# GpSimd weight splitting: a separate add for the last eight columns of each chunk, with a new zero tile in the constants area

A Trainium2 kernel in raw Bass, reviewed for correctness before it was run.

## The reference

~~~python
import jax, jax.numpy as jnp
from jax import lax
import numpy as np
import math
D_MODEL = 1024
BATCH = 1
SEQ = 1024
DEPTH = 1
N_META = 16
GRID_W = 64
HEAD_DIM = 64
N_Q_HEADS = 8
N_KV_HEADS = 2
GQA_GROUP = N_Q_HEADS // N_KV_HEADS
ATTN_WIDTH = N_Q_HEADS * HEAD_DIM
KV_WIDTH = N_KV_HEADS * HEAD_DIM
FOURIER_GROUPS = 8
FOURIER_GROUP_DIM = 64
FOURIER_WIDTH = FOURIER_GROUPS * FOURIER_GROUP_DIM
MIX_WIDTH = FOURIER_WIDTH + ATTN_WIDTH
IN_WIDTH = 2 * FOURIER_WIDTH + ATTN_WIDTH + 2 * KV_WIDTH + ATTN_WIDTH
SPLIT_POINTS = (FOURIER_WIDTH, 2 * FOURIER_WIDTH, 2 * FOURIER_WIDTH + ATTN_WIDTH,
                2 * FOURIER_WIDTH + ATTN_WIDTH + KV_WIDTH,
                2 * FOURIER_WIDTH + ATTN_WIDTH + 2 * KV_WIDTH)
Q_BLOCK = 128
ROPE_THETA = 10000.0
AXIS_ROT_DIM = HEAD_DIM // 2
AXIS_N_FREQ = AXIS_ROT_DIM // 2
EPS = 1e-6
def rmsnorm(x, g):
    xf = x.astype(jnp.float32)
    y = xf * lax.rsqrt(jnp.mean(xf * xf, axis=-1, keepdims=True) + EPS)
    return (y * g.astype(jnp.float32)).astype(x.dtype)
def axial_rope_tables(n_tok):
    rows = n_tok // GRID_W
    j = jnp.arange(n_tok, dtype=jnp.int32)
    row = (j // GRID_W - rows // 2).astype(jnp.float32)
    col = (j % GRID_W - GRID_W // 2).astype(jnp.float32)
    freqs = 1.0 / (ROPE_THETA ** (jnp.arange(AXIS_N_FREQ, dtype=jnp.float32) * 2.0 / AXIS_ROT_DIM))
    ang = jnp.concatenate([row[:, None] * freqs, col[:, None] * freqs], axis=-1)
    ang = jnp.concatenate([jnp.zeros((N_META, HEAD_DIM // 2), jnp.float32), ang], axis=0)
    return jnp.cos(ang), jnp.sin(ang)
def apply_rope(x, cos, sin):
    b, h, l, d = x.shape
    xf = x.astype(jnp.float32).reshape(b, h, l, d // 2, 2)
    x0, x1 = xf[..., 0], xf[..., 1]
    out = jnp.stack([x0 * cos - x1 * sin, x0 * sin + x1 * cos], axis=-1)
    return out.reshape(b, h, l, d).astype(x.dtype)
def gqa_block(q_blk, k, v):
    s = jnp.einsum('bkgqd,bksd->bkgqs', q_blk, k).astype(jnp.float32) * (HEAD_DIM ** -0.5)
    p = jax.nn.softmax(s, axis=-1)
    return jnp.einsum('bkgqs,bksd->bkgqd', p.astype(v.dtype), v)
def fourier_branch(f_in, w_fmix, b_fmix):
    b, l, _ = f_in.shape
    f = f_in.reshape(b, l, FOURIER_GROUPS, FOURIER_GROUP_DIM).astype(jnp.float32)
    fr = jnp.real(jnp.fft.fftn(f, axes=(1, 3), norm='ortho')).astype(f_in.dtype)
    out = jnp.einsum('blgc,gcd->blgd', fr, w_fmix) + b_fmix
    return out.reshape(b, l, FOURIER_WIDTH)
def attention_branch(q, k, v, q_g, k_g, cos, sin, n_tok):
    b, l, _ = q.shape
    q = q.reshape(b, l, N_Q_HEADS, HEAD_DIM).transpose(0, 2, 1, 3)
    k = k.reshape(b, l, N_KV_HEADS, HEAD_DIM).transpose(0, 2, 1, 3)
    v = v.reshape(b, l, N_KV_HEADS, HEAD_DIM).transpose(0, 2, 1, 3)
    q = apply_rope(rmsnorm(q, q_g), cos, sin)
    k = apply_rope(rmsnorm(k, k_g), cos, sin)
    q = q.reshape(b, N_KV_HEADS, GQA_GROUP, l, HEAD_DIM)
    out_meta = gqa_block(q[:, :, :, :N_META], k, v)
    n_blk = n_tok // Q_BLOCK
    q_real = q[:, :, :, N_META:].reshape(b, N_KV_HEADS, GQA_GROUP, n_blk, Q_BLOCK, HEAD_DIM)
    q_real = q_real.transpose(3, 0, 1, 2, 4, 5)
    out_real = lax.map(lambda qb: gqa_block(qb, k, v), q_real)
    out_real = out_real.transpose(1, 2, 3, 0, 4, 5).reshape(b, N_KV_HEADS, GQA_GROUP, n_tok, HEAD_DIM)
    out = jnp.concatenate([out_meta, out_real], axis=3).reshape(b, N_Q_HEADS, l, HEAD_DIM)
    return out.transpose(0, 2, 1, 3).reshape(b, l, ATTN_WIDTH)
def first_inputs(seed: int = 0) -> dict:
    key = jax.random.key(seed)
    ks = jax.random.split(key, 10)
    f32 = jnp.float32
    x = jax.random.normal(ks[0], (BATCH, SEQ, D_MODEL), f32)
    meta_tokens = jax.random.normal(ks[1], (N_META, D_MODEL), f32)
    norm_g = 1.0 + 0.05 * jax.random.normal(ks[2], (DEPTH, D_MODEL), f32)
    w_in = jax.random.normal(ks[3], (DEPTH, D_MODEL, IN_WIDTH), f32) * D_MODEL ** -0.5
    w_fmix = jax.random.normal(ks[4], (DEPTH, FOURIER_GROUPS, FOURIER_GROUP_DIM, FOURIER_GROUP_DIM), f32) * FOURIER_GROUP_DIM ** -0.5
    b_fmix = 0.02 * jax.random.normal(ks[5], (DEPTH, FOURIER_GROUPS, FOURIER_GROUP_DIM), f32)
    q_norm_g = 1.0 + 0.05 * jax.random.normal(ks[6], (DEPTH, HEAD_DIM), f32)
    k_norm_g = 1.0 + 0.05 * jax.random.normal(ks[7], (DEPTH, HEAD_DIM), f32)
    w_out = jax.random.normal(ks[8], (DEPTH, MIX_WIDTH, D_MODEL), f32) * MIX_WIDTH ** -0.5
    final_g = 1.0 + 0.05 * jax.random.normal(ks[9], (D_MODEL,), f32)
    return {"x": x, "meta_tokens": meta_tokens, "norm_g": norm_g, "w_in": w_in,
            "w_fmix": w_fmix, "b_fmix": b_fmix, "q_norm_g": q_norm_g, "k_norm_g": k_norm_g,
            "w_out": w_out, "final_g": final_g}
def first_block(x, meta_tokens, norm_g, w_in, w_fmix, b_fmix, q_norm_g, k_norm_g, w_out, final_g):
    b, n_tok, d = x.shape
    cos, sin = axial_rope_tables(n_tok)
    meta = jnp.broadcast_to(meta_tokens.astype(x.dtype)[None], (b, N_META, d))
    h = jnp.concatenate([meta, x], axis=1)
    for i in range(DEPTH):
        u = rmsnorm(h, norm_g[i])
        proj = jnp.einsum('bld,de->ble', u, w_in[i])
        f_in, f_gate, q, k, v, a_gate = jnp.split(proj, SPLIT_POINTS, axis=-1)
        f_out = fourier_branch(f_in, w_fmix[i], b_fmix[i]) * jax.nn.silu(f_gate)
        a_out = attention_branch(q, k, v, q_norm_g[i], k_norm_g[i], cos, sin, n_tok) * jax.nn.silu(a_gate)
        mixed = jnp.concatenate([f_out, a_out], axis=-1)
        h = h + jnp.einsum('ble,ed->bld', mixed, w_out[i])
    h = rmsnorm(h, final_g)
    return h[:, N_META:]
ATT_HEADS = 8
ATT_WIDTH = ATT_HEADS * HEAD_DIM
CONV_GROUPS = 8
CONV_WIDTH = D_MODEL - ATT_WIDTH
CONV_K = 3
FFN_CONV_K = 3
D_FF = 2816
RMS_EPS = 1e-6
IN_COLS = 3 * ATT_WIDTH + 3 * CONV_WIDTH + 2 * D_MODEL
IN_SPLITS = (ATT_WIDTH, 2 * ATT_WIDTH, 3 * ATT_WIDTH,
             3 * ATT_WIDTH + CONV_WIDTH, 3 * ATT_WIDTH + 2 * CONV_WIDTH,
             3 * ATT_WIDTH + 3 * CONV_WIDTH, 3 * ATT_WIDTH + 3 * CONV_WIDTH + D_MODEL)
def rms_norm(x, g):
    xf = x.astype(jnp.float32)
    var = jnp.mean(xf * xf, axis=-1, keepdims=True)
    return (xf * lax.rsqrt(var + RMS_EPS) * g.astype(jnp.float32)).astype(x.dtype)
def causal_dwconv(u, w):
    kw = w.shape[0]
    s = u.shape[1]
    up = jnp.pad(u, ((0, 0), (kw - 1, 0), (0, 0)))
    y = up[:, 0:s, :] * w[0]
    for i in range(1, kw):
        y = y + up[:, i:i + s, :] * w[i]
    return y
def stick_breaking_attention(q, k, v):
    _, _, s, dh = q.shape
    scale = 1.0 / math.sqrt(dh)
    outs = []
    for blk in range(s // Q_BLOCK):
        t0 = blk * Q_BLOCK
        t1 = t0 + Q_BLOCK
        qb = q[:, :, t0:t1]
        kb = k[:, :, :t1]
        vb = v[:, :, :t1]
        z = jnp.einsum("bhqd,bhkd->bhqk", qb, kb).astype(jnp.float32) * scale
        t_idx = t0 + jnp.arange(Q_BLOCK)[:, None]
        s_idx = jnp.arange(t1)[None, :]
        strict = s_idx < t_idx
        log_keep = jnp.where(strict, jax.nn.log_sigmoid(-z), 0.0)
        later = lax.cumsum(log_keep, axis=3, reverse=True) - log_keep
        w = jnp.where(strict, jnp.exp(jax.nn.log_sigmoid(z) + later), 0.0)
        outs.append(jnp.einsum("bhqk,bhkd->bhqd", w, vb.astype(jnp.float32)))
    return jnp.concatenate(outs, axis=2).astype(q.dtype)
def second_inputs(seed: int = 0) -> dict:
    key = jax.random.key(seed)
    ks = jax.random.split(key, 14)
    f32 = jnp.float32
    def nrm(k, shape, fan_in):
        return jax.random.normal(k, shape, f32) * (fan_in ** -0.5)
    def gain(k):
        return 1.0 + 0.05 * jax.random.normal(k, (DEPTH, D_MODEL), f32)
    return {
        "x": jax.random.normal(ks[0], (BATCH, SEQ, D_MODEL), f32),
        "norm_mix_pre": gain(ks[1]),
        "w_in": nrm(ks[2], (DEPTH, D_MODEL, IN_COLS), D_MODEL),
        "conv_mix_w": nrm(ks[3], (DEPTH, CONV_K, CONV_WIDTH), CONV_K),
        "w_att_branch": nrm(ks[4], (DEPTH, ATT_WIDTH, D_MODEL), ATT_WIDTH),
        "w_conv_branch": nrm(ks[5], (DEPTH, CONV_WIDTH, D_MODEL), CONV_WIDTH),
        "w_out": nrm(ks[6], (DEPTH, D_MODEL, D_MODEL), D_MODEL),
        "norm_mix_post": gain(ks[7]),
        "norm_ffn_pre": gain(ks[8]),
        "w_up": nrm(ks[9], (DEPTH, D_MODEL, 2 * D_FF), D_MODEL),
        "conv_ffn_w": nrm(ks[10], (DEPTH, FFN_CONV_K, 2 * D_FF), FFN_CONV_K),
        "w_down": nrm(ks[11], (DEPTH, D_FF, D_MODEL), D_FF),
        "norm_ffn_post": gain(ks[12]),
    }
def second_block(x, norm_mix_pre, w_in, conv_mix_w, w_att_branch, w_conv_branch, w_out,
              norm_mix_post, norm_ffn_pre, w_up, conv_ffn_w, w_down, norm_ffn_post):
    b, s, _ = x.shape
    for l in range(DEPTH):
        h = rms_norm(x, norm_mix_pre[l])
        proj = h @ w_in[l]
        q, k, v, cb, cc, cx, g_att, g_conv = jnp.split(proj, IN_SPLITS, axis=-1)
        def heads(t):
            return t.reshape(b, s, ATT_HEADS, HEAD_DIM).transpose(0, 2, 1, 3)
        o = stick_breaking_attention(heads(q), heads(k), heads(v))
        y_att = o.transpose(0, 2, 1, 3).reshape(b, s, ATT_WIDTH) @ w_att_branch[l]
        y_conv = (cb * causal_dwconv(cc * cx, conv_mix_w[l])) @ w_conv_branch[l]
        merged = jax.nn.sigmoid(g_att) * y_att + jax.nn.sigmoid(g_conv) * y_conv
        x = x + rms_norm(merged @ w_out[l], norm_mix_post[l])
        h = rms_norm(x, norm_ffn_pre[l])
        u = causal_dwconv(h @ w_up[l], conv_ffn_w[l])
        a, g = jnp.split(u, 2, axis=-1)
        f = (jax.nn.gelu(g, approximate=True) * a) @ w_down[l]
        x = x + rms_norm(f, norm_ffn_post[l])
    return x
def setup_inputs(seed=0):
    out = dict(first_inputs(seed))
    for name, value in second_inputs(seed + 1).items():
        if name != "x":
            out[name + "_2"] = value
    return out
def reference(
    x, meta_tokens, norm_g, w_in, w_fmix, b_fmix, q_norm_g, k_norm_g, w_out, final_g,
    norm_mix_pre_2, w_in_2, conv_mix_w_2, w_att_branch_2, w_conv_branch_2, w_out_2,
    norm_mix_post_2, norm_ffn_pre_2, w_up_2, conv_ffn_w_2, w_down_2, norm_ffn_post_2,
):
    x = first_block(
        x, meta_tokens, norm_g, w_in, w_fmix, b_fmix, q_norm_g, k_norm_g, w_out, final_g,
    )
    return second_block(
        x, norm_mix_pre_2, w_in_2, conv_mix_w_2, w_att_branch_2, w_conv_branch_2, w_out_2,
        norm_mix_post_2, norm_ffn_pre_2, w_up_2, conv_ffn_w_2, w_down_2, norm_ffn_post_2,
    )
_drawn_inputs = setup_inputs
def setup_inputs(seed=0):
    import zlib
    import numpy as np
    out = dict(_drawn_inputs(seed))
    spreads = {}
    factors = {'b_fmix': 4.271, 'q_norm_g': 8.0, 'k_norm_g': 8.0}
    for name, (base, spread) in spreads.items():
        noise = np.random.default_rng([zlib.crc32(name.encode()), seed]).standard_normal(out[name].shape)
        drawn = base * np.exp(spread * noise) if base else spread * noise
        out[name] = __import__('jax').numpy.asarray(drawn.astype(out[name].dtype))
    for name, factor in factors.items():
        out[name] = (out[name] * factor).astype(out[name].dtype)
    return out
~~~

## The kernel before

This version passed the check below.

Parts that the change does not touch are left out, as marked.

~~~python
from contextlib import ExitStack
import concourse.bass as bass
import numpy as np
from concourse import mybir
F32 = mybir.dt.float32
F32R = mybir.dt.float32r
ALU = mybir.AluOpType
ACT = mybir.ActivationFunctionType
AX = mybir.AxisListType.X
P = 128
D = 1024
KT = D // P
N_TOK = 1024
TT = N_TOK // P
META = 16
POS = N_TOK + META
EPS = 1e-6
DH = 64
HEADS = 8
KV_HEADS = 2
GROUP = HEADS // KV_HEADS
FW = 512
FOLD = POS // 2
FOLDS = 522
NF = 5
REST = {0: FOLD + 1 - 4 * P, 1: FOLD - 1 - 4 * P}
HALF = FOLD // 2
SLOT = 4 * HALF
WCH = 1024
KEYS = 1044
KPART = KEYS // 3
KTILES = 9
FF = 2816
FT = FF // P
NEG = -1.0e30
VROWS = FT * 2 + 4 + 4
GATE1 = 1792
C_FIN = 0
C_DFT = C_FIN + 4
C_FGATE = C_DFT + 4
C_KV = C_FGATE + 4
C_Q = C_KV + 2
C_AGATE = C_Q + 4
C_OUT = C_AGATE + 4
C_V2 = C_OUT + 8
C_QK2 = C_V2 + 4
C_CONV = C_QK2 + 8
C_MRG = C_CONV + 12
C_OUT2 = C_MRG + 24
C_UP = C_OUT2 + 8
C_DOWN = C_UP + 2 * FT
C_END = C_DOWN + 2 * FT
T_FIN = 0
T_DFT = T_FIN + 2 * NF
T_KV = T_DFT + 32
T_Q = T_KV + KTILES
T_OUT = T_Q + TT
T_V2 = T_OUT + 2 * TT
T_OUT2 = T_V2 + TT
U_FGATE = 0
U_AGATE = 4
U_QK2 = 8
U_CONV = 16
U_MRG = 28
U_UP = U_MRG + 32
N_U = 0
N_A1 = N_U + KTILES
N_A2 = N_A1 + KTILES
N_A3 = N_A2 + TT
N_A4 = N_A3 + TT
def tm_signals():
    groups = [(2 * NF, C_FIN + 4)]
    for h in range(2):
        groups += [(4, C_DFT + 2 * h + 1), (4, C_DFT + 2 * h + 2), (8, None)]
    groups += [(KTILES, C_KV + 2), (TT, C_Q + 4), (TT, C_OUT + 4), (TT, C_OUT + 8), (TT, C_V2 + 4),
               (TT, C_OUT2 + 4), (TT, C_OUT2 + 8)]
    out, count = [], 0
    for units, used in groups:
        for u in range(units):
            if used is not None and u == units - 1:
                out.append(("w_used", used))
            else:
                count += 1
                out.append(("tm_mm", count))
    return out
SEMS = """
w_staged0 w_staged1 w_hi w_split w_used tm_mm tm_free fm_free nt_in0 nt_in1 nt_xn nt_mm nt_hi nt_free
v_chain a_chain rs_ss rs_y consts vec_zero vec_in vec_t vec_done rope_in cw_zero cw_in cw_mm cw_hi cw_done
fold_sum fold_hi fold_done fpad tm_hi tail_in tail_hi tail_done ch_a ch_out
gate_exp gate_out gate_stored vv_set
pr_sq pr_rope pr_t pr_hi pr_done kv_khh kv_kll kv_vhi kdup
sc_mm sc_max sc_exp pt_mm pt_zero pt_hi pt_lo av_mm ag_in0 ag_in1 o_out o_hi o_lo
mf_in mf_hi mf_done op_in0 op_in1 gains_in x1_out x1_stored
st_a st_v z_mm z_l z_e z_w wt_mm wt_hi wt_lo av2_mm at_out ones_set
at_hi at_done cv_pad cv_cc cv_out cv_hi cv_done mg_exp mg_out mg_st0 mg_st1 mr_in0 mr_in1 mr_hi mr_done
gains2_in xr_in0 xr_in1 x2_out x2_stored
up_c up_s up_g up_f dn_hi dn_lo dn_ya dn_yv gains3_in xf_in0 xf_in1 f_out f_stored
""".split()
def two_block_kernel(nc, a, const, scratch, out):
    ctx = ExitStack()
    with ctx:
        S = {name: ctx.enter_context(nc.semaphore(name)) for name in SEMS}
        TM = tm_signals()
        base = (nc.sbuf_base + 63) // 64 * 64
        def at(name, shape, first, dt=F32):
            size = int(np.prod(shape[1:]))
            assert first + size <= TOP, (name, first + size, TOP)
            return nc.alloc_sbuf_tensor_at(name, shape, dt, offset=base + 4 * first)
        TOP = (nc.sbuf_top - base) // 4
        WS = at("w_staging", [P, 2, SLOT], 0)
        WR = at("w_ring", [P, 4, 2, SLOT], 2 * SLOT, F32R)
        c0 = 10 * SLOT
        IDENT = at("ident", [P, P], c0)
        VEC = at("vectors", [P, 3, VROWS], c0 + 128)
        SS = at("sumsq", [P, 16], c0 + 288)
        LN = at("ln", [P, 16], c0 + 304)
        YY = at("rsqrt_guess", [P, 16], c0 + 320)
        MM = at("mean", [P, 16], c0 + 336)
        YA = at("newton_a", [P, 16], c0 + 352)
        YB = at("newton_b", [P, 16], c0 + 368)
        RSTD = at("rstd", [P, 16], c0 + 384)
        RX = at("rstd_x", [P, 16], c0 + 400)
        MX = at("row_max", [P, 2], c0 + 416)
        NB = at("minus_max", [P, 2], c0 + 424)
        MASK = at("causal_masks", [P, 2, P], c0 + 432)
        c1 = c0 + 688
        ROPE = at("rope", [P, 4, KTILES, DH], c1)
        A0 = c1 + 4 * KTILES * DH
        R1 = A0
        R2 = A0 + 17408
        assert TOP - R2 >= 22400 - 64, TOP - R2
        XIN, XN, GB = {}, {}, {}
        for block_uses, first in (((N_U, N_A1), R2 + 10240), ((N_A2, N_A3, N_A4), R2 + 8192)):
            xin = at(f"xin{block_uses[0]}", [P, 2, D], first)
            xn = at(f"xn{block_uses[0]}", [P, 2, D], first + 2048)
            gain = at(f"gain{block_uses[0]}", [P, D], first + 4096)
            for use in block_uses:
                XIN[use], XN[use], GB[use] = xin, xn, gain
        UT = at("u_t", [P, KT, POS], R2)
        FSUM = at("fold_sum", [P, 2, FOLDS], R2 + 15360)
        AF = at("u_folded", [P, 2, KT, 2 * FOLDS - 2], R1, F32R)
        FC = at("f_in", [P, 2, 2, NF, FW], R2, F32R)
        DE = at("dft", [P, 2, 2, 4, HALF], R1, F32R)
        TAILR = at("dft_tail_raw", [P, 4, HALF], R2 + 10240)
        TAIL = at("dft_tail", [P, 2, 4, HALF], R2 + 11280, F32R)
        CWRAW = at("channel_raw", [P, 2, P], R2 + 19456)
        WBD = at("w_fmix_blocks", [P, 4, P], R2 + 19712)
        CW = at("channel_w", [P, 2, 2, 4, P], R2 + 20224, F32R)
        ROPER = at("rope_raw", [P, 2, KTILES, DH], R2 + 16416)
        GAINS = at("qk_gains", [P, 2, DH], R2 + 17568)
        VROW = at("vector_rows", [VROWS, 3, P], R2 + 17696)
        CHA = at("channel_a", [P, 2, HALF], R1 + 4160)
        FT1 = at("f_out", [P, 4, N_TOK], R2 + 15360)
        A1 = at("u", [P, 2, KT, POS], R1, F32R)
        GE = at("gate_e", [P, 2, N_TOK], R2 + 10240)
        QS = at("q_stack", [P, HEADS, N_TOK], R2, F32R)
        KHH = at("k_hi_hi", [P, KV_HEADS, KEYS], R2 + 8192, F32R)
        KLL = at("k_lo_lo", [P, KV_HEADS, KEYS], R2 + 10280, F32R)
        VV = at("v_hi_ones_lo", [P, KTILES, KV_HEADS, 3 * DH], R2 + 12368, F32R)
        T0 = R2 + 15824
        SQ = at("square", [P, 2, FW], T0)
        YN = at("normed", [P, FW], T0 + 1024)
        YC = at("times_cos", [P, FW], T0 + 1536)
        YS = at("times_sin", [P, FW], T0 + 2048)
        RQ = at("rotated", [P, 2, FW], T0 + 2560)
        GE2 = at("gate_e2", [P, 2, N_TOK], T0 + 3584)
        PR = at("probs", [P, 2, KEYS], T0)
        AG = at("a_gate", [P, 2, FW], T0 + 2088)
        RC = at("row_sum_inv", [DH, FW], T0 + 3112)
        OT = at("attended", [P, 2, FW], T0 + 3624)
        PT = at("probs_t", [P, 2, KTILES, 4 * P], R1, F32R)
        MIXA = at("mixed_a", [P, 2, 4, N_TOK], R1 + 9216, F32R)
        MFR = at("mixed_f_raw", [P, 4, N_TOK], R2)
        MIXF = at("mixed_f", [P, 2, 4, N_TOK], R1, F32R)
        H = at("h", [P, TT, D], R2)
        XR = at("x_again", [P, 2, FW], R2 + 13312)
        GF = at("final_gain", [P, D], R2 + 14336)
        JUNK = at("junk", [P, D], R2 + 15360)
        A2 = at("h2", [P, 2, KT, N_TOK], R1, F32R)
        V2 = at("v2", [P, 2, TT, FW], R2, F32R)
        QT = at("q2_t", [P, 4, N_TOK], R2 + 8192)
        KT2 = at("k2_t", [P, 4, N_TOK], R2 + 12288)
        AT = at("att_t", [P, 4, N_TOK], R2 + 16384)
        WT = at("stick_w_t", [P, 2, TT, 4 * P], R1, F32R)
# ... lines 185 to 187 left out
        ZL = at("softplus_part", [P, 2, N_TOK], R1 + 11264)
        ZS = at("softplus", [P, 2, N_TOK], R1 + 13312)
        ONES = at("ones", [P, N_TOK], R1 + 15360)
        ATS = at("att_split", [P, 2, 4, N_TOK], R2, F32R)
        CTS = at("conv_split", [P, 2, 4, N_TOK], R2 + 8192, F32R)
        CCB = at("cc", [P, N_TOK], R2 + 16384)
        PROD = at("cc_cx", [P, N_TOK + 2], R2 + 17408)
        CY = at("conv_y", [P, N_TOK], R2 + 18440)
        CO = at("conv_out", [P, N_TOK], R2 + 19464)
        MGE = at("merge_gates", [P, 2, N_TOK], R2 + 16384)
        MGO = at("merged", [P, 2, N_TOK], R2 + 18432)
        MRR = at("merged_raw", [P, 2, N_TOK], R2 + 16384)
        MR = at("merged_split", [P, 2, KT, N_TOK], R1, F32R)
        Y = at("mix_out", [P, TT, D], R2)
        GP = at("post_gain", [P, D], R2 + 13312)
        JUNK2 = at("junk2", [P, D], R2 + 14336)
        XRR = at("x1_again", [P, 2, D], R2 + 15360)
        UB = at("up_buf", [P, 3, N_TOK], c1)
        A4 = at("ffn_in", [P, 2, KT, N_TOK], c1 + 3072, F32R)
        FFT = at("ffn_mid", [P, FT, N_TOK], TOP - FT * N_TOK)
        FS = at("ffn_split", [P, 2, 2, FW], c1 + 3072, F32R)
        Y2 = at("ffn_out", [P, 4, D], c1 + 5120)
        XF = at("x2_again", [P, 2, D], c1 + 9216)
        GL = at("last_gain", [P, D], c1 + 11264)
        JUNK3 = at("junk3", [P, D], c1 + 12288)
        PB = ctx.enter_context(nc.psum_tensor("psum", [P, 8, 512], F32))
# ... lines 214 to 216 left out
            return PB[:, 2 * d:2 * d + 2, :].rearrange("p b (k n) -> p (b k) n", n=P)
        def tm_bank(n):
            return 4 + n % 4
        def slot(c):
            return WR[:, c % 4, 0, :], WR[:, c % 4, 1, :]
        def plain(r):
            return r.bitcast(F32)
        def tokens_of(u):
            return (META + P * u, P) if u < TT else (0, META)
        def folded(n):
            h, i = divmod(n, NF)
            return h, h * FOLDS + P * i, (P if i < 4 else REST[h])
        w_dram = weight_chunks(a, const)
        block = ctx.enter_context(nc.Block())
        @block.sync
        def _(sp):
            for c in range(C_UP):
                if c >= 2:
                    sp.wait_ge(S["w_split"], c - 1)
                width, parts = w_dram[c]
                for first, src in parts:
                    size = int(np.prod(src.shape[1:]))
                    dst = WS[:, c % 2, first:first + size]
                    if len(src.shape) == 3:
                        dst = dst.rearrange("p (k n) -> p k n", k=src.shape[1])
                    sp.dma_start(dst, src).then_inc(S[f"w_staged{c % 2}"], 16)
            up = a["w_up_2"][0].rearrange("(k p) n -> p k n", p=P)
            with sp.Fori(0, FT) as j:
                for s in range(2):
                    sp.wait_ge(S["w_split"], j * 2 + (C_UP + s - 1))
                    sp.dma_start(WS[:, s, 0:WCH].rearrange("p (k n) -> p k n", k=KT),
                                 up[:, :, bass.ds(j * P + s * FF, P)]).then_inc(S[f"w_staged{s}"], 16)
            down = a["w_down_2"][0].rearrange("(k p) n -> p k n", p=P)
            for half in range(2):
                with sp.Fori(0, FT // 2) as j:
                    for s in range(2):
                        sp.wait_ge(S["w_split"], j * 2 + (C_DOWN + FT * half + s - 1))
                        sp.dma_start(WS[:, s, 0:WCH].rearrange("p (k n) -> p k n", k=1),
                                     down[:, bass.ds(j * 2 + s, 1), :]).then_inc(S[f"w_staged{s}"], 16)
        @block.gpsimd
        def _(pool):
            def split(c, s, r, width, staged, free):
                pool.wait_ge(S[f"w_staged{s}"], staged)
                if free is not None:
                    pool.wait_ge(S["w_used"], free)
                pool.tensor_scalar(WR[:, r, 0, 0:width], WS[:, s, 0:width], 1.0, 0.0, ALU.mult,
                                   ALU.add).then_inc(S["w_hi"], 1)
                pool.wait_ge(S["w_hi"], c + 1)
                pool.tensor_tensor(WR[:, r, 1, 0:width], WS[:, s, 0:width], plain(WR[:, r, 0, 0:width]),
                                   ALU.subtract).then_inc(S["w_split"], 1)
            peeled = C_FGATE + 2
            staged = [0, 0]
            for c in range(peeled):
                staged[c % 2] += 16 * len(w_dram[c][1])
                split(c, c % 2, c % 4, w_dram[c][0], staged[c % 2], c - 3 if c >= 4 else None)
            spans = [(peeled, C_MRG, 1), (C_MRG, C_OUT2, 3), (C_OUT2, C_END, 1)]
            for c_from, c_to, kind in spans:
                if kind == 3:
                    with pool.Fori(0, (c_to - c_from) // 12) as i:
                        loads = [0, 0]
                        for k in range(12):
                            c = c_from + k
                            loads[c % 2] += 32 if k % 3 == 2 else 16
                            split(i * 12 + c, c % 2, c % 4, WCH, i * 128 + (staged[c % 2] + loads[c % 2]),
                                  i * 12 + (c - 3))
                    staged = [staged[0] + 256, staged[1] + 256]
                else:
                    whole = (c_to - c_from) // 4 * 4
                    with pool.Fori(0, whole // 4) as i:
                        for k in range(4):
                            c = c_from + k
                            split(i * 4 + c, c % 2, c % 4, WCH, i * 32 + (staged[c % 2] + 16 * (k // 2 + 1)),
                                  i * 4 + (c - 3))
                    staged = [staged[0] + 8 * whole, staged[1] + 8 * whole]
                    for c in range(c_from + whole, c_to):
                        staged[c % 2] += 16
                        split(c, c % 2, c % 4, WCH, staged[c % 2], c - 3)
        @block.tensor
        def _(pe):
            n_nt, n_tm, n_fm = 0, 0, 0
            def settle(nt=0, tm=0, fm=0):
                for name, count in (("nt_free", nt), ("tm_free", tm), ("fm_free", fm)):
                    if count:
                        pe.wait_ge(S[name], count)
            def three(dst, sh, sl, mh, ml, first, last):
                pe.matmul(dst, sh, mh, start=first, stop=False)
                pe.matmul(dst, sh, ml, start=False, stop=False)
                return pe.matmul(dst, sl, mh, start=False, stop=last)
            def transpose_tile(n, n0, first_use, rows=P):
                pe.wait_ge(S["nt_xn"], n + 1)
                if n - first_use >= 2:
                    pe.wait_ge(S["nt_free"], n - 1)
                for k in range(KT):
                    ins = pe.transpose(pair_tiles(n % 2)[:, k, 0:rows], XN[first_use][0:rows, n % 2, P * k:P * k + P],
                                       IDENT[0:rows, 0:rows])
                ins.then_inc(S["nt_mm"], 1)
            def tm_units(t0, units, c0, chunks, ncols, stat, after=None):
                for u in range(units):
                    n = t0 + u
                    if u >= 4:
                        pe.wait_ge(S["tm_free"], n - 3)
                    d = None
                    for j in range(chunks):
                        if u == 0:
                            pe.wait_ge(S["w_split"], c0 + j + 1)
                        mh, ml = slot(c0 + j)
                        for q in range(WCH // ncols):
# ... lines 324 to 331 left out
                    if u < units - 1:
                        ins.then_inc(S["tm_mm"], 1)
                    if after is not None:
                        after(u)
            def fm_unit(n, wait, c, mov):
                pe.wait_ge(S["w_split"], c + 1)
                if wait:
                    pe.wait_ge(S["fm_free"], n - 3)
                sh, sl = slot(c)
                for h in range(2):
# ... lines 342 to 365 left out
            pe.wait_ge(S["tail_done"], 1)
            pe.wait_ge(S["tm_free"], 2 * NF)
            for h in range(2):
                for kind in range(2):
                    c = C_DFT + 2 * h + kind
                    pe.wait_ge(S["w_split"], c + 1)
                    mh, ml = slot(c)
                    for ct in range(4):
                        n = T_DFT + 16 * h + 4 * kind + ct
                        pe.wait_ge(S["tm_free"], n - 3)
                        for i in range(NF):
                            sh, sl = (FC[:, x, kind, i, P * ct:P * ct + P] for x in range(2))
                            vh, vl = ((v[:, HALF * i:HALF * (i + 1)] for v in (mh, ml)) if i < 4 else
                                      (TAIL[:, x, 2 * h + kind, :] for x in range(2)))
                            ins = three(PB[:, tm_bank(n), 0:HALF], sh, sl, vh, vl, i == 0, i == NF - 1)
                        ins.then_inc(S["w_used"] if ct == 3 else S["tm_mm"], 1)
                pe.wait_ge(S["tm_free"], T_DFT + 16 * h + 8)
                pe.wait_ge(S["cw_done"], 2)
                for j in range(4):
                    for kind in range(2):
                        n = T_DFT + 16 * h + 8 + 2 * j + kind
                        pe.wait_ge(S["tm_free"], n - 3)
                        three(PB[:, tm_bank(n), 0:HALF], CW[:, 0, kind, j, :], CW[:, 1, kind, j, :],
                              DE[:, 0, kind, j, :], DE[:, 1, kind, j, :], True, True).then_inc(S["tm_mm"], 1)
            for t in range(KTILES):
                transpose_tile(N_A1 + t, N_A1, N_A1, tokens_of(t)[1])
# ... lines 392 to 542 left out
            for f in range(KT):
                u, c = U_MRG + 4 * f, C_MRG + 3 * f
                fm_unit(u, True, c, a2_half).then_inc(S["w_used"], 1)
                fm_unit(u + 1, True, c + 1, a2_half).then_inc(S["w_used"], 1)
                pe.wait_ge(S["w_split"], c + 3)
                pe.wait_ge(S["at_done"], 4)
                pe.wait_ge(S["cv_done"], 4)
                sh, sl = slot(c + 2)
                for br, m in enumerate((ATS, CTS)):
                    pe.wait_ge(S["fm_free"], u + 2 + br - 3)
                    for h in range(2):
                        for k in range(4):
# ... lines 555 to 569 left out
            with pe.Fori(0, FT // 2) as i:
                for s in range(4):
                    pe.wait_ge(S["w_split"], i * 4 + (C_UP + s + 1))
                    pe.wait_ge(S["fm_free"], i * 4 + (U_UP + s - 3))
                    for h in range(2):
                        for k in range(KT):
# ... lines 576 to 578 left out
                    ins.then_inc(S["w_used"], 1)
            pe.wait_ge(S["fm_free"], U_UP + 2 * FT)
            for half in range(2):
                if half:
                    pe.wait_ge(S["dn_ya"], 4)
                    pe.wait_ge(S["dn_yv"], 4)
                def down(j, s, first=False, last=False):
                    c = C_DOWN + FT * half
                    pe.wait_ge(S["w_split"], j + (c + 1))
                    pe.wait_ge(S["dn_lo"], j + (FT * half + 1))
                    r = (c + s) % 4
# ... lines 590 to 603 left out
        def _(act):
# ... lines 605 to 623 left out
            def load_tile(use, t, src, wait=None):
                if wait is not None:
                    act.wait_ge(S["nt_xn"], wait)
                act.dma_start(XIN[use][0:src.shape[0], (use + t) % 2, :], src).then_inc(S[f"nt_in{(use + t) % 2}"], 16)
            load_tile(N_U, 0, x_rows(0))
# ... lines 629 to 645 left out
            for t in range(KTILES + 1):
                if t < KTILES:
                    rows = tokens_of(t)[1]
                    act.wait_ge(S[f"nt_in{t % 2}"], 16 * (t // 2 + 1))
                    if t >= 2:
                        act.wait_ge(S["nt_mm"], t - 1)
                    link(act.activation(XN[N_U][0:rows, t % 2, :], XIN[N_U][0:rows, t % 2, :], ACT.Square,
                                        accum_out=SS[0:rows, t:t + 1]))
                    guess(rows, t, 1, 1.0 / D, False)
                if t:
                    first, rows = tokens_of(t - 1)
                    act.wait_ge(S["nt_mm"], t)
                    act.activation(UT[:, :, first:first + rows], pair_tiles((t - 1) % 2)[:, :, 0:rows],
                                   ACT.Copy).then_inc(S["nt_free"], 1)
                if t + 2 < KTILES:
                    load_tile(N_U, t + 2, x_rows(t + 2), t + 1)
            act.wait_ge(S["nt_xn"], KTILES)
            act.wait_ge(S["nt_mm"], KTILES)
            act.dma_start(TAILR[:, :, :], const["dft_tail"]).then_inc(S["tail_in"], 16)
            for j in range(2 * KT):
# ... lines 666 to 681 left out
            for h in range(2):
# ... lines 683 to 688 left out
                for j in range(4):
                    n = T_DFT + 16 * h + 8 + 2 * j
                    ready(n)
                    if j >= 2 or h:
                        act.wait_ge(S["tm_free"], n - 2 if j >= 2 else T_DFT + 16)
                    act.activation(CHA[:, j % 2, :], PB[:, tm_bank(n), 0:HALF], ACT.Identity,
                                   bias=VEC[:, 0, nf + 4 + j:nf + 5 + j]).then_inc(S["ch_a"], 1)
            act.wait_ge(S["w_used"], C_DFT + 4)
            act.wait_ge(S["tm_free"], T_KV)
            load_tile(N_A1, 0, x_rows(0))
            load_tile(N_A1, 1, x_rows(1))
            for t in range(KTILES):
                n = N_A1 + t
                first, rows = tokens_of(t)
                if t + 2 < KTILES:
                    load_tile(N_A1, t + 2, x_rows(t + 2), n + 1)
                act.wait_ge(S["nt_mm"], n + 1)
                act.activation(A1[:, 0, :, first:first + rows], pair_tiles(n % 2)[:, :, 0:rows],
                               ACT.Copy).then_inc(S["nt_hi"], 1)
            for f in range(4):
                act.wait_ge(S["w_used"], C_FGATE + f + 1)
# ... lines 710 to 807 left out
            for m in range(2, 2 * TT):
                act.wait_ge(S["tm_free"], T_OUT + m - 1)
                load_residual(m)
            def hi_of_tile(n, dst, t):
                act.wait_ge(S["nt_mm"], n + 1)
                act.activation(dst[:, 0, :, P * t:P * t + P], pair_tiles(n % 2), ACT.Copy).then_inc(S["nt_hi"], 1)
            act.wait_ge(S["tm_free"], T_V2)
            for s in range(TT + 2):
                if s < TT:
# ... lines 817 to 826 left out
            act.wait_ge(S["x1_stored"], 16 * TT)
            act.wait_ge(S["nt_free"], N_A3)
            for u in range(TT):
                n = T_V2 + u
                ready(n)
                act.activation(V2[:, 0, u, :], PB[:, tm_bank(n), :], ACT.Copy).then_inc(S["tm_hi"], 1)
            for f in range(8):
                act.wait_ge(S["w_used"], C_QK2 + f + 1)
                act.activation((QT if f < 4 else KT2)[:, f % 4, :], pair((U_QK2 + f) % 4), ACT.Copy,
                               scale=DH ** -0.5 if f < 4 else 1.0).then_inc(S["fm_free"], 1)
            def stacks(h):
                r = DH * (h % 2)
                act.wait_ge(S["fm_free"], U_CONV)
                if h:
                    act.wait_ge(S["z_mm"], TT * h)
# ... lines 842 to 892 left out
            act.wait_ge(S["at_done"], 4)
            act.wait_ge(S["nt_free"], N_A4)
            for f in range(5):
                if f < 4:
                    act.wait_ge(S["w_used"], C_CONV + 3 * f + 1)
                    if f:
                        act.wait_ge(S["fm_free"], U_CONV + 3 * f - 2)
                    act.activation(CCB[:, :], pair((U_CONV + 3 * f) % 4), ACT.Copy).then_inc(S["cv_cc"], 1)
                if f:
                    act.wait_ge(S["fm_free"], U_CONV + 3 * f)
                    act.activation(CTS[:, 0, f - 1, :], CO[:, :], ACT.Copy).then_inc(S["cv_hi"], 1)
            act.wait_ge(S["cv_done"], 4)
# ... lines 905 to 928 left out
            for m in range(2 * TT):
                c, u = divmod(m, TT)
                n = T_OUT2 + m
                ready(n)
                act.activation(Y[:, u, FW * c:FW * c + FW], PB[:, tm_bank(n), :], ACT.Copy).then_inc(S["tm_free"], 1)
            def load_x1(t):
                act.dma_start(XRR[:, t % 2, :], x1_rows(t)).then_inc(S[f"xr_in{t % 2}"], 16)
            load_x1(0)
            load_x1(1)
            act.wait_ge(S["tm_free"], T_OUT2 + 2 * TT)
            for s in range(TT + 2):
                if s < TT:
# ... lines 941 to 952 left out
            act.wait_ge(S["x2_stored"], 16 * TT)
            act.wait_ge(S["nt_free"], N_A4 + TT)
            with act.Fori(0, FT // 2) as i:
                for s in range(4):
# ... lines 957 to 961 left out
                    if g:
                        act.wait_ge(S["fm_free"], i * 4 + (U_UP + s + 1))
                        act.activation(UB[:, 1, :], UB[:, 1, :], ACT.Gelu_apprx_tanh).then_inc(S["up_g"], 1)
            def load_x2(m):
# ... lines 966 to 1005 left out
        def _(v):
# ... lines 1007 to 1025 left out
            def normalise(use, t, src, rstd, rows=P):
                n = use + t
                if t >= 2:
                    v.wait_ge(S["nt_mm"], n - 1)
                v.scalar_tensor_tensor(out=XN[use][0:rows, n % 2, :], in0=src, scalar=rstd, in1=GB[use][0:rows, :],
                                       op0=ALU.mult, op1=ALU.mult).then_inc(S["nt_xn"], 1)
            def lo_of_tile(n, dst, first, rows=P):
                v.wait_ge(S["nt_hi"], n - N_A1 + 1)
                v.tensor_tensor(dst[:, 1, :, first:first + rows], pair_tiles(n % 2)[:, :, 0:rows],
                                plain(dst[:, 0, :, first:first + rows]), ALU.subtract).then_inc(S["nt_free"], 1)
            v.memset(VROW[:, :, :], 0.0).then_inc(S["vec_zero"], 1)
            v.memset(WBD[:, :, :], 0.0).then_inc(S["cw_zero"], 1)
# ... lines 1038 to 1051 left out
            v.tensor_copy(VEC[:, :, :], PB[:, 7, 0:3 * VROWS].rearrange("p (i m) -> p i m", i=3)).then_inc(S["vec_done"], 1)
            v.wait_ge(S["nt_free"], KTILES)
            def fold_lo(j):
                k, h = divmod(j, 2)
# ... lines 1056 to 1059 left out
            for j in range(2 * KT):
# ... lines 1061 to 1065 left out
                v.tensor_tensor(FSUM[:, h, 1 - h:FOLD - h], UT[:, k, 1:FOLD], UT[:, k, POS - 1:FOLD:-1],
                                ALU.subtract if h else ALU.add).then_inc(S["fold_sum"], 1)
                if j:
                    fold_lo(j - 1)
# ... lines 1070 to 1079 left out
            for u in range(2 * NF):
                h, _, rows = folded(u)
                v.wait_ge(S["tm_hi"], u + 1)
                v.tensor_tensor(FC[0:rows, 1, h, u % NF, :], PB[0:rows, tm_bank(T_FIN + u), :],
                                plain(FC[0:rows, 0, h, u % NF, :]), ALU.subtract).then_inc(S["tm_free"], 1)
            for h in range(2):
                for m in range(8):
                    n = T_DFT + 16 * h + m
                    v.wait_ge(S["tm_hi"], 2 * NF + 8 * h + m + 1)
                    v.tensor_tensor(DE[:, 1, m // 4, m % 4, :], PB[:, tm_bank(n), 0:HALF],
                                    plain(DE[:, 0, m // 4, m % 4, :]), ALU.subtract).then_inc(S["tm_free"], 1)
                skip = META - 1 if h == 0 else 0
                drop = 0 if h == 0 else 1
                for j in range(4):
# ... lines 1094 to 1097 left out
                    v.tensor_tensor(FT1[:, j, k0 + skip - META:k0 + HALF - META], CHA[:, j % 2, skip:HALF],
                                    PB[:, tm_bank(n + 1), skip:HALF], ALU.subtract).then_inc(S["tm_free"], 1)
                    last = POS - k0 - META
                    v.tensor_tensor(FT1[:, j, last:last - (HALF - drop):-1], CHA[:, j % 2, 0:HALF - drop],
                                    PB[:, tm_bank(n + 1), 0:HALF - drop], ALU.add).then_inc(S["tm_free"], 1)
            for t in range(KTILES + 1):
                if t < KTILES:
# ... lines 1105 to 1114 left out
            for f in range(4):
                e = GE[:, f % 2, :]
                gate(pair(f), e, f + 1)
                v.tensor_tensor(e, pair(f), e, ALU.mult).then_inc(S["fm_free"], 1)
                v.wait_ge(S["fm_free"], f + 1)
                v.tensor_tensor(FT1[:, f, :], FT1[:, f, :], e, ALU.mult).then_inc(S["gate_out"], 1)
            v.wait_ge(S["gate_stored"], 64)
# ... lines 1122 to 1131 left out
            def rotate_rest(n, m, q, t, rows, nh):
# ... lines 1133 to 1136 left out
                v.tensor_tensor(heads(YN[0:rows, 0:w]), heads(PB[0:rows, tm_bank(n), 0:w]),
                                RSTD[0:rows, col:col + nh].unsqueeze(2).broadcast_to([rows, nh, DH]),
                                ALU.mult).then_inc(S["tm_free"], 1)
                v.wait_ge(S["tm_free"], n + 1)
                mark(v.tensor_tensor(heads(YC[0:rows, 0:w]), heads(YN[0:rows, 0:w]),
                                     ROPE[0:rows, 2 * q, t, :].unsqueeze(1).broadcast_to([rows, nh, DH]), ALU.mult))
# ... lines 1143 to 1145 left out
                if m >= 2:
                    v.wait_ge(S["pr_t"], m - 1)
                v.tensor_tensor(RQ[0:rows, m % 2, 0:w], YC[0:rows, 0:w], YS[0:rows, 0:w], ALU.add).then_inc(S["pr_rope"], 1)
            for u in range(KTILES + 1):
                if u < KTILES:
# ... lines 1151 to 1176 left out
            for f in range(4):
                e = GE2[:, f % 2, :]
                gate(pair(f), e, 4 + f + 1)
                v.tensor_tensor(e, pair(f), e, ALU.mult).then_inc(S["fm_free"], 1)
                v.wait_ge(S["fm_free"], 4 + f + 1)
                v.tensor_scalar(e, e, 1.0, None, ALU.mult).then_inc(S["gate_out"], 1)
            def probs_lo(i):
# ... lines 1184 to 1231 left out
            for m in range(2 * TT):
# ... lines 1233 to 1235 left out
                v.tensor_tensor(H[:, u, FW * c:FW * c + FW], PB[:, tm_bank(T_OUT + m), :], XR[:, m % 2, :],
                                ALU.add).then_inc(S["tm_free"], 1)
            v.wait_ge(S["gains_in"], 32)
            v.wait_ge(S["tm_free"], T_V2)
            for s in range(TT + 2):
                if s < TT:
# ... lines 1242 to 1251 left out
            for u in range(TT):
                n = T_V2 + u
                v.wait_ge(S["tm_hi"], 2 * NF + 16 + u + 1)
                v.tensor_tensor(V2[:, 1, u, :], PB[:, tm_bank(n), :], plain(V2[:, 0, u, :]), ALU.subtract)\
                 .then_inc(S["tm_free"], 1)
            def stacks_lo(h):
                r = DH * (h % 2)
# ... lines 1259 to 1264 left out
            def exponent(i):
# ... lines 1266 to 1276 left out
                link(v.tensor_tensor(s, z, l, ALU.subtract))
                v.tensor_tensor(diag, diag, MASK[:, 1, :], ALU.add).then_inc(S["z_e"], 1)
            def weights_lo(i, n):
                t, c = i % TT, i % 4
# ... lines 1281 to 1325 left out
            for f in range(5):
                if f < 4:
                    u = U_CONV + 3 * f
                    v.wait_ge(S["w_used"], C_CONV + 3 * f + 2)
                    v.wait_ge(S["cv_cc"], f + 1)
                    v.tensor_tensor(PROD[:, 2:N_TOK + 2], pair((u + 1) % 4), CCB[:, :], ALU.mult).then_inc(S["fm_free"], 1)
                    v.wait_ge(S["fm_free"], u + 1)
                    v.tensor_scalar(CY[:, :], PROD[:, 2:N_TOK + 2], VEC[:, 2, nf + f:nf + f + 1], None,
                                    ALU.mult).then_inc(S["fm_free"], 1)
                    v.wait_ge(S["fm_free"], u + 2)
                    for i in (1, 0):
                        link(v.scalar_tensor_tensor(out=CY[:, :], in0=PROD[:, i:N_TOK + i], scalar=VEC[:, i, nf + f:nf + f + 1],
# ... lines 1338 to 1342 left out
                if f < 4:
                    v.wait_ge(S["w_used"], C_CONV + 3 * f + 3)
                    v.tensor_tensor(CO[:, :], pair((u + 2) % 4), CY[:, :], ALU.mult).then_inc(S["fm_free"], 1)
                    v.wait_ge(S["fm_free"], u + 3)
            for f in range(KT):
                u = U_MRG + 4 * f
                for g in range(2):
                    v.wait_ge(S["mg_exp"], 2 * f + g + 1)
                    v.tensor_scalar(MGE[:, g, :], MGE[:, g, :], 1.0, None, ALU.add).then_inc(S["fm_free"], 1)
                v.wait_ge(S["fm_free"], u + 2)
                link(v.reciprocal(MGE[:, :, :], MGE[:, :, :]))
                v.wait_ge(S["w_used"], C_MRG + 3 * f + 3)
                for g in range(2):
                    v.tensor_tensor(MGE[:, g, :], pair((u + 2 + g) % 4), MGE[:, g, :], ALU.mult).then_inc(S["fm_free"], 1)
                v.wait_ge(S["fm_free"], u + 4)
                if f >= 2:
                    v.wait_ge(S[f"mg_st{f % 2}"], 16 * (f // 2))
                v.tensor_tensor(MGO[:, f % 2, :], MGE[:, 0, :], MGE[:, 1, :], ALU.add).then_inc(S["mg_out"], 1)
            for f in range(KT):
                v.wait_ge(S["mr_hi"], f + 1)
                v.tensor_tensor(MR[:, 1, f, :], MRR[:, f % 2, :], plain(MR[:, 0, f, :]), ALU.subtract).then_inc(S["mr_done"], 1)
            v.wait_ge(S["gains2_in"], 32)
            for s in range(TT + 2):
                if s < TT:
# ... lines 1367 to 1369 left out
                    v.wait_ge(S[f"xr_in{s % 2}"], 16 * (s // 2 + 1))
                    v.tensor_tensor(Y[:, s, :], Y[:, s, :], XRR[:, s % 2, :], ALU.add).then_inc(S["x2_out"], 1)
                if 1 <= s <= TT:
                    t = s - 1
# ... lines 1374 to 1421 left out
N_CONSTS = 3
# ... lines 1423 to 1482 left out
_INS = ["x", "meta_tokens", "norm_g", "w_in", "w_fmix", "b_fmix", "q_norm_g", "k_norm_g", "w_out", "final_g",
        "norm_mix_pre_2", "w_in_2", "conv_mix_w_2", "w_att_branch_2", "w_conv_branch_2", "w_out_2",
        "norm_mix_post_2", "norm_ffn_pre_2", "w_up_2", "conv_ffn_w_2", "w_down_2", "norm_ffn_post_2"]
_SCRATCH = {"mixed_f": (512, N_TOK), "a_gate": (512, N_TOK), "x1": (N_TOK, D), "merged": (D, N_TOK), "x2": (N_TOK, D)}
def kernel(**inputs):
# ... lines 1488 to 1491 left out
    for name in _INS:
        array = np.ascontiguousarray(inputs[name])
        arrays[f"in_{name}"] = array
        a[name] = nc.dram_tensor(f"in_{name}", array.shape, mybir.dt.from_np(array.dtype), kind="ExternalInput").ap()
    for name, array in constants().items():
        arrays[f"const_{name}"] = array
        const[name] = nc.dram_tensor(f"const_{name}", array.shape, F32, kind="ExternalInput").ap()
    scratch = {name: nc.dram_tensor(f"scratch_{name}", shape, F32, kind="Internal").ap()
               for name, shape in _SCRATCH.items()}
    out = nc.dram_tensor("out_0", (1, N_TOK, D), F32, kind="ExternalOutput").ap()
# ... lines 1502 to 1505 left out
~~~

## The change

Each staged weight chunk is rounded into a float32r high part and a float32r remainder on GpSimd. The change produces the last eight columns of the high part with a `tensor_tensor` add of a small zero tile, and leaves the other `width - 8` columns to the existing `tensor_scalar`. The zero tile is set once at the start of the GpSimd program and awaited through a new semaphore `zero_set`. The single `w_hi` increment stays on the second instruction, so all counts of `w_hi` and `w_split` keep their values.

~~~diff
--- before.py
+++ after.py
@@ -83,9 +83,9 @@
                 count += 1
                 out.append(("tm_mm", count))
     return out
 SEMS = """
-w_staged0 w_staged1 w_hi w_split w_used tm_mm tm_free fm_free nt_in0 nt_in1 nt_xn nt_mm nt_hi nt_free
+zero_set w_staged0 w_staged1 w_hi w_split w_used tm_mm tm_free fm_free nt_in0 nt_in1 nt_xn nt_mm nt_hi nt_free
 v_chain a_chain rs_ss rs_y consts vec_zero vec_in vec_t vec_done rope_in cw_zero cw_in cw_mm cw_hi cw_done
 fold_sum fold_hi fold_done fpad tm_hi tail_in tail_hi tail_done ch_a ch_out
 gate_exp gate_out gate_stored vv_set
 pr_sq pr_rope pr_t pr_hi pr_done kv_khh kv_kll kv_vhi kdup
@@ -119,8 +119,9 @@
         YA = at("newton_a", [P, 16], c0 + 352)
         YB = at("newton_b", [P, 16], c0 + 368)
         RSTD = at("rstd", [P, 16], c0 + 384)
         RX = at("rstd_x", [P, 16], c0 + 400)
+        ZERO = at("zero", [P, 8], c0 + 280)
         MX = at("row_max", [P, 2], c0 + 416)
         NB = at("minus_max", [P, 2], c0 + 424)
         MASK = at("causal_masks", [P, 2, P], c0 + 432)
         c1 = c0 + 688
@@ -258,13 +259,16 @@
             def split(c, s, r, width, staged, free):
                 pool.wait_ge(S[f"w_staged{s}"], staged)
                 if free is not None:
                     pool.wait_ge(S["w_used"], free)
-                pool.tensor_scalar(WR[:, r, 0, 0:width], WS[:, s, 0:width], 1.0, 0.0, ALU.mult,
-                                   ALU.add).then_inc(S["w_hi"], 1)
+                w = width - 8
+                pool.tensor_tensor(WR[:, r, 0, w:width], WS[:, s, w:width], ZERO[:, :], ALU.add)
+                pool.tensor_scalar(WR[:, r, 0, 0:w], WS[:, s, 0:w], 1.0, 0.0, ALU.mult, ALU.add).then_inc(S["w_hi"], 1)
                 pool.wait_ge(S["w_hi"], c + 1)
                 pool.tensor_tensor(WR[:, r, 1, 0:width], WS[:, s, 0:width], plain(WR[:, r, 0, 0:width]),
                                    ALU.subtract).then_inc(S["w_split"], 1)
+            pool.memset(ZERO[:, :], 0.0).then_inc(S["zero_set"], 1)
+            pool.wait_ge(S["zero_set"], 1)
             peeled = C_FGATE + 2
             staged = [0, 0]
             for c in range(peeled):
                 staged[c % 2] += 16 * len(w_dram[c][1])
~~~

## The check

The check is the build for the chip, then a run in the instruction-level simulator with its race detector on. The run must end, and the outputs must be finite and agree with the reference within bounds. The ways it can end:

A. it passes
B. a data race: two accesses to the same memory (SBUF, PSUM or DRAM) that nothing orders, a PSUM bank conflict among them
C. a semaphore race: a wait that different increments can meet, or an increment or clear that is not ordered with a wait and can change what the wait sees
D. deadlock or hang: instructions wait on each other for ever, whether the build finds the cycle, the simulator stops, or the run times out
E. NaN or inf turns up in an output or on the way
F. wrong values: finite, but they differ from the reference by more than the check allows
G. a read of memory that was never written or still holds another tile's data, or an access out of bounds
H. the build refuses the kernel: no space, an operand or instruction that the hardware rules do not allow, or a check of the builder such as low-precision accumulation
I. the chip stops the program with an error

## The review, before the run

**Placement of `ZERO` (highest risk).** `ZERO = at("zero", [P, 8], c0 + 280)` covers words 280 to 287 after `c0`.

Its neighbour is `VEC = at("vectors", [P, 3, VROWS], c0 + 128)`. `FT` is 2816 / 128 = 22, so `VROWS` is 44 + 4 + 4 = 52. `VEC` therefore holds 156 words and covers 128 to 283. `SS` starts at 288, so the free gap is only 284 to 287.

The first four words of `ZERO` are thus `VEC[:, 2, 48:52]`. `at` checks only against `TOP`, and the kernel overlays tensors everywhere, so the build has no reason to object.

Who touches words 280 to 283:
- GpSimd writes them with `pool.memset(ZERO[:, :], 0.0)`.
- GpSimd reads them in every `split`, through `ZERO[:, :]`.
- VectorE writes them with `v.tensor_copy(VEC[:, :, :], ...)`, which increments `vec_done`.

Nothing orders GpSimd against that copy.
- `zero_set` is awaited by GpSimd alone.
- For chunks 0 to 3, `split` waits only on `w_staged0` or `w_staged1`, because `free` is `None`. Those come from SP's loads, which do not depend on `vec_done`.
- The vector path runs from the `VROW` memset through the loads and transposes into bank 7 to the copy. Nothing visible in it waits on a GpSimd semaphore, and it needs no split weight.
- From chunk 4 on, `w_used >= 1` does put the reads after the vector work, because the first projection needs the folded activations.

That leaves the memset and four early reads unordered with the VectorE write. These are write/write and read/write conflicts on the same bytes of all 128 partitions.

**Do the values suffer?** Probably not. The visible uses are taps 0 to 2 at rows `nf + f` and the bias at `VEC[:, 0, nf + 4 + j]`. By the row count, the tail rows of tap 2 look like padding left at zero by `v.memset(VROW[:, :, :], 0.0)`. The copy would then write 0.0 over 0.0. A race detector compares addresses and order, so equal values do not excuse the pair.

**High tail to remainder, same engine (second risk).** The tail `tensor_tensor` has no increment of its own. The following `tensor_scalar` increments `w_hi`, and then the subtract reads all `width` columns.
- The Trainium skill's PSUM page says GpSimd's queue is strict FIFO.
- The GPSIMD reference says each Q7 core works on its own 16 partitions. Writer and reader are therefore the same core for each byte, and the stale-read hazard between different cores does not arise.
- If the detector requires each producer's own increment, this place would be a data race as well.

**Checked and found safe.**
- `w_hi` still rises once per chunk against `c + 1`, and `w_split` once, in the peeled part and in every `Fori` trip.
- `zero_set` rises once and is waited for at 1 before any split.
- Widths are 1024, or up to `SLOT` = 4 × 260 = 1040. So `w` is 1016 or 1032, and the two column ranges tile the chunk without gap or overlap.
- Reuse of ring slot `c % 4` is still guarded by `w_used` before both high writes.
- Staging reuse is still guarded by `w_split`, which follows all three reads of `WS`.
- Operand shapes agree at `[P, 8]`. The fp32-in, float32r-out form of `tensor_tensor` is already used by the subtract.
- No PSUM operand is involved, and all starts are 4-byte aligned.
- One more semaphore keeps the list below the 256 on the core, of which some are reserved.
- `ZERO` is wholly written before its first read.
- Numerically, x + 0 rounded to float32r equals x·1 + 0 rounded, and the remainder is taken from the stored high part.

**Least trust:** the offset `c0 + 280` beside the 156-word `VEC`, with the VectorE copy unordered against the first four GpSimd splits.

A 5%, B 89%, C 1%, D 1%, E 0.5%, F 1%, G 1.5%, H 0.8%, I 0.2%.

Forecast: B.

## The result

The version failed with a data race.

~~~text
RaceCondition: Single-core race (core 0)
WRITE(vectors_52) without proper synchronization with prior op READ(zero_61) which is Pool instruction #16, but this WRITE is only synchronized with Pool instructions through #4.
Prior Instruction I-425 :  PL TensorTensor wait:S[w_staged1]>=32 out=[dt.float32r@w_ring_50_set+7256:[[8320, 128], [1, 8]]] in=[dt.float32@w_staging_49_set+2056:[[2080, 128], [1, 8]], dt.float32@zero_61_set:[[8, 128], [1, 8]]] op=AluOpType.add 
Current Instruction I-12109 : DVE TensorCopy wait:S[vec_t]>=1 out=[dt.float32@vectors_52_set:[[156, 128], [1, 156]]] in=[dt.float32@psum_set+3584:[[4096, 128], [1, 156]]]  update:S[vec_done]++1
~~~

## The repair

A later version passed the same check. Against the failing version:

~~~diff
--- before.py
+++ after.py
@@ -114,23 +114,23 @@
         VEC = at("vectors", [P, 3, VROWS], c0 + 128)
         SS = at("sumsq", [P, 16], c0 + 288)
         LN = at("ln", [P, 16], c0 + 304)
         YY = at("rsqrt_guess", [P, 16], c0 + 320)
         MM = at("mean", [P, 16], c0 + 336)
         YA = at("newton_a", [P, 16], c0 + 352)
         YB = at("newton_b", [P, 16], c0 + 368)
         RSTD = at("rstd", [P, 16], c0 + 384)
         RX = at("rstd_x", [P, 16], c0 + 400)
-        ZERO = at("zero", [P, 8], c0 + 280)
+        ZERO = at("zero", [P, 8], c0 + 688)
         MX = at("row_max", [P, 2], c0 + 416)
         NB = at("minus_max", [P, 2], c0 + 424)
         MASK = at("causal_masks", [P, 2, P], c0 + 432)
-        c1 = c0 + 688
+        c1 = c0 + 696
         ROPE = at("rope", [P, 4, KTILES, DH], c1)
         A0 = c1 + 4 * KTILES * DH
         R1 = A0
         R2 = A0 + 17408
         assert TOP - R2 >= 22400 - 64, TOP - R2
         XIN, XN, GB = {}, {}, {}
         for block_uses, first in (((N_U, N_A1), R2 + 10240), ((N_A2, N_A3, N_A4), R2 + 8192)):
             xin = at(f"xin{block_uses[0]}", [P, 2, D], first)
             xn = at(f"xn{block_uses[0]}", [P, 2, D], first + 2048)
~~~

## Which parts matter

Each of these was run through the same check:

- only the part of the repair at lines 123 to 123 (from `ZERO = at("zero", [P, 8], c0 + 280)`) of the failing version: failed with a data race ("RaceCondition: Single-core race (core 0) / WRITE(rope_65) without proper synchronization with prior op READ(zero_61) which is Pool instruction #16, but this WRITE is only synchronized with Pool instructions through #4. / Prior Instruction I-425 :  PL TensorTensor wait:S[w_staged1]>=32 out=[dt.float32r@w_ring_50_set+7256:[[8320, 128], [1, 8]]] in=[dt.float32@w_staging_49_set+2056:[[2080, 128], [1, 8]], dt.float32@zero_61_set:[[8, 128], [1, 8]]] op=AluOpType.add ")
- only the part of the repair at lines 127 to 127 (from `c1 = c0 + 688`) of the failing version: failed with a data race, as before

## Why

**The fault.** The fault is one offset:

`ZERO = at("zero", [P, 8], c0 + 280)`

The neighbour below it is `VEC = at("vectors", [P, 3, VROWS], c0 + 128)`. `FT` is 2816 / 128 = 22, so `VROWS` is 44 + 4 + 4 = 52 and `VEC` has 3 × 52 = 156 words per partition. It covers words 128 to 283 after `c0`. `ZERO` covers 280 to 287, so its first four words are `VEC[:, 2, 48:52]`. Of its eight words only 284 to 287 were free, because `SS` starts at 288. The helper `at` compares the end of a tensor with `TOP` and nothing else, so the overlap went through the build.

**How the message comes about.** The prior instruction is the new tail add in `split`. Its output offset is 7256 = 3 × 2080 + 1016. With `SLOT` = 1040 and `w` = 1024 − 8 = 1016, that is ring slot `r` = 3. Its staging offset is 2056 = 1040 + 1016, so `s` = 1.

The wait `w_staged1>=32` is met by the second load into staging slot 1. Together these give chunk `c` = 3, the fourth pass of the peeled loop. For that chunk `free` is `None`, so the add waits only for a load issued by SP.

The current instruction is the VectorE copy `v.tensor_copy(VEC[:, :, :], ...)`. It waits for `vec_t` and writes all 156 words of `VEC`. That wait brings it no knowledge of Pool past instruction #4, while the read is #16. Read and write touch the same four words with no order between them, which is the reported race.

**What the repair does.** Two lines remove it together.
- `ZERO = at("zero", [P, 8], c0 + 688)` takes the tile out of `VEC`. `MASK` is 256 words from 432, so it ends exactly at 688.
- `c1 = c0 + 696` opens words 688 to 695 by moving `ROPE` and everything based on `c1` up by eight.

The runs of the parts show that neither line is enough alone. With only the first, `ZERO` lies on the first eight words of `ROPE`, and the race becomes `WRITE(rope_65)` against the same chunk-3 read. With only the second, `ZERO` still lies on `VEC`, and the failure is as before.

This is a cure, not a silencing. The zero tile now has words of its own, so there is no conflict left to order. The eight words fit, since the assert on `TOP - R2` still held in the passing build.

The repair leaves `split`, `zero_set` and the missing increment on the tail add unchanged, and that version passes. Those lines are not the fault.

**Not settled.** The evidence does not show why the synchronised count is #4, nor which Pool instruction that is. The message does not name the memset of `ZERO` against the copy. The detector stopped at one pair.

## On a chip

The order is missing on a chip too, since the copy shown waits only for `vec_t` and the chunk-3 add only for its load. By the code shown the values would probably survive, because `VROW` is cleared to zero and rows 48 to 51 of the third vector look like padding, so zero would meet zero. The lines that fill `VROW` are left out, so this rests on a partial reading of the code; if those rows held data, the high part of four of the last eight columns of a chunk split after the copy would be off by it, and the remainder, which is taken from the stored high part, would make up for most of that at a loss of precision.

## The review in hindsight

The review was right, and its first section decided it: it computed `VROWS` = 52, placed `VEC` on words 128 to 283, and saw that `ZERO` at 280 takes four of them. It then asked which engines touch those words and found no wait between the VectorE copy and the splits of chunks 0 to 3. The reported read belongs to chunk 3, inside that range.

It also kept the question of values apart from the question of order. That is why it chose a data race although it expected zeros to be written over zeros.

One statement goes further than the printed pair. The review counts the memset as unordered with the copy. The tool says the copy is synchronised with Pool through instruction #4, and only the nine split instructions of chunks 0 to 2 are seen between the memset and #16, which puts the memset after that point, unordered with the copy as the review said.

Its second risk, the tail add without its own increment, was left conditional. The repaired version passes with that code unchanged, which closes it for this detector.

## What to carry to other kernels

When a tensor is placed by a hand-written offset, work out the end of the neighbour below and the start of the one above from the real constants, since a helper that checks only the upper limit accepts any overlap. When a tile is moved out of an overlap, check the new place the same way: here moving `ZERO` alone only exchanged `VEC` for `ROPE`. If two tensors share bytes, list the engines that touch each and look for a wait between them; equal values do not make an unordered pair pass a race detector.
